# A change to a kernel

A Trainium2 kernel in raw Bass for eight cores. Each change is traced through the code before it is run; then its result is given, and at the end why.

## The inputs

From the reference program:

~~~python
D_MODEL = 1024
BATCH = 1
SEQ = 2048
DEPTH = 1
D_CONV = D_MODEL
CONV_WIDTH = 3
HEAD_DIM = 64
N_HEADS = D_MODEL // HEAD_DIM
N_KV_HEADS = 2
GROUP = N_HEADS // N_KV_HEADS
D_ATTN = N_HEADS * HEAD_DIM
D_KV = N_KV_HEADS * HEAD_DIM
WINDOW = 128
BLOCK = WINDOW
ROPE_THETA = 10000.0
RMS_EPS = 1e-6
SPLITS = (D_CONV, D_CONV, D_CONV, D_CONV, D_ATTN, D_KV, D_KV, D_ATTN, D_MODEL, D_MODEL)
D_IN = int(sum(SPLITS))
SPLIT_IDX = [int(s) for s in np.cumsum(SPLITS)[:-1]]
kernel_name = "hybrid_shortconv_swa_sink_gated_merge"
_drawn_inputs = setup_inputs
def setup_inputs(seed: int = 0) -> dict:
    key = jax.random.key(seed)
    ks = jax.random.split(key, 10)
    f32 = jnp.float32
    x = jax.random.normal(ks[0], (BATCH, SEQ, D_MODEL), f32)
    g_pre = 1.0 + 0.05 * jax.random.normal(ks[1], (DEPTH, D_MODEL), f32)
    g_post = 1.0 + 0.05 * jax.random.normal(ks[2], (DEPTH, D_MODEL), f32)
    w_in = jax.random.normal(ks[3], (DEPTH, D_MODEL, D_IN), f32) * D_MODEL ** -0.5
    w_conv = jax.random.normal(ks[4], (DEPTH, CONV_WIDTH, D_CONV), f32) * CONV_WIDTH ** -0.5
    sinks = 0.5 * jax.random.normal(ks[5], (DEPTH, N_HEADS), f32)
    w_proj_conv = jax.random.normal(ks[6], (DEPTH, D_CONV, D_MODEL), f32) * D_CONV ** -0.5
    w_proj_attn = jax.random.normal(ks[7], (DEPTH, D_ATTN, D_MODEL), f32) * D_ATTN ** -0.5
    w_out = jax.random.normal(ks[8], (DEPTH, D_MODEL, D_MODEL), f32) * D_MODEL ** -0.5
    return {"x": x, "g_pre": g_pre, "g_post": g_post, "w_in": w_in, "w_conv": w_conv,
            "sinks": sinks, "w_proj_conv": w_proj_conv, "w_proj_attn": w_proj_attn, "w_out": w_out}
def setup_inputs(seed=0):
    import zlib
    import numpy as np
    out = dict(_drawn_inputs(seed))
    spreads = {}
    factors = {'sinks': 8.0}
    for name, (base, spread) in spreads.items():
        noise = np.random.default_rng([zlib.crc32(name.encode()), seed]).standard_normal(out[name].shape)
        drawn = base * np.exp(spread * noise) if base else spread * noise
        out[name] = __import__('jax').numpy.asarray(drawn.astype(out[name].dtype))
    for name, factor in factors.items():
        out[name] = (out[name] * factor).astype(out[name].dtype)
    return out
~~~

## The kernel

This version passes the check below. Parts that the changes do not touch are left out, as marked.

~~~python
from contextlib import ExitStack
import numpy as np
import concourse.bass as bass
from concourse import mybir
F32 = mybir.dt.float32
F32R = mybir.dt.float32r
ACT = mybir.ActivationFunctionType
ALU = mybir.AluOpType
P = 128
CORES = 8
SEQ, D = 2048, 1024
KT = D // P
T = SEQ // CORES
TT = T // P
HALO = P
TILES = TT + 1
HEADS, HD, KVH = 16, 64, 2
UNIT_HEADS = 4
BLOCKS = TT
STEPS = HEADS // UNIT_HEADS * BLOCKS
EPS = 1e-6
MASKED = -1e30
TAPS = 3
HALF = 512
COLS = 1024
KV, Q, CONV, ZA, GATES, YAB, Y, UNITS = 0, 2, 10, 42, 50, 66, 82, 90
SLABS = KT // 2
Y_ORDER = [(0, 0), (0, 1), (1, 0), (1, 1), (0, 2), (0, 3), (1, 2), (1, 3)]
RAW_PAIRS = 3
BUFS = 5
AHEAD = 4
RING = 4
USE_KV, USE_Q = 0, TILES
USE_CONV = USE_Q + 2 * TT
USE_ZA = USE_CONV + 4 * KT
USE_GATES = USE_ZA + KT // 2
USE_YAB = USE_GATES + 4 * TT
USE_MERGED = USE_YAB + 4 * TT
def scores_after(step):
    return CONV + 2 + 4 * step
def build(nc, x, weights, g_pre, g_post, w_conv, sinks, tables, masks, out):
    ctx = ExitStack()
    with ctx:
        def sbuf(name, shape, dtype=F32):
            return ctx.enter_context(nc.sbuf_tensor(name, shape, dtype))
        def sem(name):
            return ctx.enter_context(nc.semaphore(name))
        def f32(ap):
            return ap.bitcast(F32)
        w_raw = sbuf("w_raw", [P, RAW_PAIRS, 2, COLS])
        w_hi = sbuf("w_hi", [P, BUFS, COLS], F32R)
        w_lo = sbuf("w_lo", [P, BUFS, COLS], F32R)
        h_hi = sbuf("h_hi", [P, KT, HALO + T], F32R)
        h_lo = sbuf("h_lo", [P, KT, HALO + T], F32R)
        x_rows = sbuf("x_rows", [P, TT, D])
        qu = sbuf("qu", [P, HEADS, T], F32R)
        kk = sbuf("kk", [P, KVH, 2, HALO + T], F32R)
        vv = sbuf("vv", [P, TILES, KVH, 2 * HD], F32R)
        ua_hi = sbuf("ua_hi", [P, KT, T], F32R)
        ua_lo = sbuf("ua_lo", [P, KT, T], F32R)
        conv = sbuf("conv", [P, KT, T])
        zc = sbuf("zc", [P, KT, T])
        att = sbuf("att", [P, KT, T])
        gates = sbuf("gates", [P, 2, TT, D])
        prob = sbuf("prob", [P, 2, UNIT_HEADS, 2 * P])
        pt_hi = sbuf("pt_hi", [P, 2, UNIT_HEADS, P], F32R)
        pt_lo = sbuf("pt_lo", [P, 2, UNIT_HEADS, P], F32R)
        otmp = sbuf("otmp", [P, 2, P])
        conv_c = sbuf("conv_c", [P, 2, T + 2])
        conv_u = sbuf("conv_u", [P, T + 2])
        conv_y = sbuf("conv_y", [P, T])
        rope = sbuf("rope", [P, TILES, 2, HD])
        mask = sbuf("mask", [P, BLOCKS + 1, 2 * P])
        ident = sbuf("ident", [P, P])
        taps = sbuf("taps", [P, KT, TAPS])
        sink = sbuf("sink", [P, HEADS])
        rowmax = sbuf("rowmax", [P, 2, UNIT_HEADS])
        negmax = sbuf("negmax", [P, 2, UNIT_HEADS])
        sinkd = sbuf("sinkd", [P, 2, UNIT_HEADS])
        rowsum = sbuf("rowsum", [P, 2, UNIT_HEADS])
        denom = sbuf("denom", [P, 2, UNIT_HEADS])
        rden = sbuf("rden", [P, 2, UNIT_HEADS])
        x_mean = sbuf("x_mean", [P, TILES])
        x_rstd = sbuf("x_rstd", [P, TILES])
        y_mean = sbuf("y_mean", [P, 2, TT])
        y_left = sbuf("y_left", [P, TT])
        y_rstd = sbuf("y_rstd", [P, TT])
        eps = sbuf("eps", [P, 1])
        power = sbuf("power", [P, 1])
        gpre_cols = sbuf("gpre_cols", [P, KT])
        carrier = sbuf("carrier", [P, 1])
        flat_gates = gates[:, :, :, :].rearrange("p m t d -> p (m t) d")
        x_normed_rows = flat_gates[:, 0:TILES, :]
        za_sig = gates[:, 1, 1, :].rearrange("p (a n) -> p a n", a=2)
        gpre_wide = prob[:, 0, :, :].rearrange("p h k -> p (h k)").rearrange("p (c n) -> p c n", n=P)
        gpost = prob[:, 1, :, :].rearrange("p h k -> p (h k)")
        halo_rows = zc[:, 0:SLABS, :].rearrange("p a n -> p (a n)")
        y_rows = zc[:, :, :].rearrange("p (t a) n -> p t (a n)", t=TT)
        att_rows = att[:, :, :].rearrange("p (r a) n -> p r (a n)", a=2)
        conv_rows = conv[:, :, :].rearrange("p (r a) n -> p r (a n)", a=2)
        rotated_q = [att_rows[:, 0, :], att_rows[:, 1, :], conv_rows[:, 2, :], conv_rows[:, 3, :]]
        rotated_k, rotate_tmp = att_rows[:, 3, :], att_rows[:, 2, :]
        ub_hi, ub_lo = qu[:, 0:KT, :], qu[:, KT:2 * KT, :]
        m_hi, m_lo = h_hi[:, :, 0:T], h_lo[:, :, 0:T]
        pt_hi_flat, pt_lo_flat = (a[:, :, :, :].rearrange("p s h n -> p (s h n)") for a in (pt_hi, pt_lo))
        zeros = qu[:, 0:2, :]
        def input_rows(t):
            return halo_rows if t == 0 else x_rows[:, t - 1, :]
        ring_ps = ctx.enter_context(nc.psum_tensor("ring_ps", [P, RING, HALF], F32))
        side_ps = ctx.enter_context(nc.psum_tensor("side_ps", [P, 4, HALF], F32))
        s_ps = side_ps[:, 0:2, :].rearrange("p k n -> p (k n)").rearrange("p (h k) -> p h k", h=UNIT_HEADS)
        pt_flat, q_flat, o_flat = side_ps[:, 0:2, :].rearrange("p k n -> p (k n)"), side_ps[:, 2, :], side_ps[:, 3, :]
        pt_ps = pt_flat.rearrange("p (s h n) -> p s h n", s=2, h=UNIT_HEADS)
        q_ps = q_flat.rearrange("p (c n) -> p c n", n=P)
        o_ps = o_flat.rearrange("p (h n) -> p h n", h=UNIT_HEADS)
        k_ps = o_flat[:, 0:TILES * P].rearrange("p (t n) -> p t n", n=P)
        m_ps = [[q_ps, o_ps], [ring_ps[:, (USE_MERGED + t) % RING, :].rearrange("p (c n) -> p c n", n=P)
                               for t in range(TT)]]
        def rows_ps(t):
            first = 2 * (t % 2)
            return side_ps[:, first:first + 2, :].rearrange("p k n -> p (k n)").rearrange("p (c n) -> p c n", n=P)
        gpre = ring_ps[:, RING - 2:RING, :].rearrange("p k n -> p (k n)")
        def bank(use):
            return ring_ps[:, use % RING, :]
        def y_bank(half, t):
            return side_ps[:, TT * half + t, :]
        x_loaded = [sem(f"x_loaded{t}") for t in range(TILES)]
        gpre_loaded = sem("gpre_loaded")
        ident_loaded = sem("ident_loaded")
# ... lines 130 to 152 left out
        k_hi_ready = sem("k_hi_ready")
        k_ready = sem("k_ready")
        q_transposed = sem("q_transposed")
        q_hi_ready = sem("q_hi_ready")
        q_ready = sem("q_ready")
        scores_ready = sem("scores_ready")
        scores_used = sem("scores_used")
        negmax_ready = sem("negmax_ready")
        exp_done = sem("exp_done")
        denom_ready = sem("denom_ready")
        rden_ready = sem("rden_ready")
        probs_ready = sem("probs_ready")
        pt_transposed = sem("pt_transposed")
        pt_hi_ready = sem("pt_hi_ready")
        pt_lo_ready = sem("pt_lo_ready")
        o_ready = sem("o_ready")
        o_moved = sem("o_moved")
        o_added = sem("o_added")
        conv_c_ready = sem("conv_c_ready")
        tap_done = sem("tap_done")
        conv_gated = sem("conv_gated")
        z_sig = sem("z_sig")
        ua_mixed = sem("ua_mixed")
        ua_hi_ready = sem("ua_hi_ready")
        ua_ready = sem("ua_ready")
        za_sig_ready = sem("za_sig_ready")
        ub_gated = sem("ub_gated")
        ub_hi_ready = sem("ub_hi_ready")
        ub_ready = sem("ub_ready")
        merged = sem("merged")
        m_transposed = sem("m_transposed")
        m_hi_ready = sem("m_hi_ready")
        m_ready = sem("m_ready")
        y_ready = sem("y_ready")
        y_mean_ready = sem("y_mean_ready")
        squares_summed = sem("squares_summed")
        y_left_ready = sem("y_left_ready")
        y_rstd_ready = sem("y_rstd_ready")
        y_gained = sem("y_gained")
        y_summed = sem("y_summed")
        out_stored = sem("out_stored")
        N_CONSTS = 4 * 16
        def token_cols(t):
            return slice(t * P, (t + 1) * P)
        def own_cols(t):
            return slice(HALO + t * P, HALO + (t + 1) * P)
        block = ctx.enter_context(nc.Block())
        @block.sync
        def _(sp):
            def load_pair(pair):
                sp.dma_start(w_raw[:, pair % RAW_PAIRS, :, :], weights[pair].rearrange("p (a n) -> p a n", a=2))\
                    .then_inc(w_loaded[pair % RAW_PAIRS], 16)
            def load_x(t):
                sp.dma_start(input_rows(t), x[t * P:(t + 1) * P, :]).then_inc(x_loaded[t], 16)
            load_x(0)
            sp.dma_start(gpre_cols[:, :], g_pre).then_inc(gpre_loaded, 16)
            sp.dma_start(ident[:, :], masks[:, 0:P]).then_inc(ident_loaded, 16)
            for unit in range(KV, Q):
                sp.dma_start(w_raw[:, 0, unit, :], weights[0, :, unit * COLS:(unit + 1) * COLS])\
                    .then_inc(kv_loaded[unit], 16)
                load_x(unit + 1)
            load_pair(1)
            sp.dma_start(rope[:, :, :, :], tables.rearrange("p (t a d) -> p t a d", t=TILES, a=2))\
                .then_inc(consts_loaded, 16)
            sp.dma_start(mask[:, :, :], masks[:, P:].rearrange("p (b k) -> p b k", b=BLOCKS + 1))\
                .then_inc(consts_loaded, 16)
            sp.dma_start(taps[:, :, :], w_conv).then_inc(consts_loaded, 16)
            sp.dma_start(sink[:, :], sinks.broadcast_to([P, HEADS])).then_inc(consts_loaded, 16)
            load_pair(2)
            for pair in range(RAW_PAIRS, UNITS // 2):
                sp.wait_ge(w_lo_ready, 2 * (pair - RAW_PAIRS) + 2)
                load_pair(pair)
            sp.wait_ge(pt_transposed, STEPS)
            sp.dma_start(gpost, g_post.broadcast_to([P, D])).then_inc(gpost_loaded, 16)
            for t in range(TT):
                for half in range(2):
                    cols = slice(half * HALF, (half + 1) * HALF)
                    sp.wait_ge(y_summed, 2 * t + half + 1)
                    sp.dma_start(out[t * P:(t + 1) * P, cols], y_rows[:, t, cols]).then_inc(out_stored, 16)
            sp.wait_ge(out_stored, TT * 2 * 16)
        @block.tensor
        def _(pe):
            def wait_weights(unit):
                pe.wait_ge(w_lo_ready, unit + 1)
            def parts(unit, k_tiles):
                return [w[:, unit % BUFS, :].rearrange("p (a n) -> p a n", a=k_tiles) for w in (w_hi, w_lo)]
            def wait_bank(use):
                if use >= RING:
                    pe.wait_ge(bank_free[use % RING], use // RING)
            def feature_unit(unit, dst, cols):
                wait_weights(unit)
                hi, lo = parts(unit, KT)
                for kt in range(KT):
                    for n, (w, moving) in enumerate(((lo, h_hi), (hi, h_lo), (hi, h_hi))):
                        ins = nc.tensor.matmul(dst, w[:, kt, :], moving[:, kt, cols],
                                               start=kt == 0 and n == 0, stop=kt == KT - 1 and n == 2)
                ins.then_inc(unit_done, 1)
            def slab(unit, s, t, dst, a_hi, a_lo, cols):
                hi, lo = parts(unit, 2)
                for a in range(2):
                    kt = 2 * s + a
                    for n, (left, w) in enumerate(((a_lo, hi), (a_hi, lo), (a_hi, hi))):
                        ins = nc.tensor.matmul(dst, left[:, kt, cols], w[:, a, :],
                                               start=kt == 0 and n == 0, stop=kt == KT - 1 and n == 2)
                return ins
            def slab_unit(unit, s, use, a_hi, a_lo, cols_of):
                wait_weights(unit)
                for t in range(TT):
                    if s == 0:
                        wait_bank(use + t)
                    ins = slab(unit, s, t, bank(use + t), a_hi, a_lo, cols_of(t))
                ins.then_inc(unit_done, 1)
            def warm_up(count):
                for _ in range(count):
                    nc.tensor.matmul(bank(USE_KV), zeros[:, 0, 0:P], zeros.rearrange("p a n -> p (a n)"),
                                     start=True, stop=True)
            def spread_gain():
                pe.wait_ge(ident_loaded, 16)
                pe.wait_ge(gpre_widened, 1)
                for c in range(KT):
                    ins = nc.tensor.transpose(gpre[:, c * P:(c + 1) * P], gpre_wide[:, c, :], ident[:, :])
                ins.then_inc(gpre_ready, 1)
            def transpose_h(t, half):
                pe.wait_ge(x_normed, 2 * t + half + 1)
                if t >= 2:
                    pe.wait_ge(h_ready, 2 * (t - 2) + half + 1)
                for c in range(half * SLABS, (half + 1) * SLABS):
                    ins = nc.tensor.transpose(rows_ps(t)[:, c, :], x_normed_rows[:, t, c * P:(c + 1) * P], ident[:, :])
                ins.then_inc(h_transposed, 1)
            def kv_tile(t, unit):
# ... lines 283 to 298 left out
                if unit == Q - 1:
                    ins.then_inc(kv_ready, 1)
                elif t == TILES - 1:
                    ins.then_inc(unit_done, 1)
            def transpose_k():
                pe.wait_ge(roped, TILES)
                for t in range(TILES):
                    ins = nc.tensor.transpose(k_ps[:, t, :], rotated_k[:, token_cols(t)], ident[:, :])
                ins.then_inc(k_transposed, 1)
            def transpose_q(n):
                pe.wait_ge(roped, TILES + n + 1)
                if n > 0:
                    pe.wait_ge(q_ready, n)
                for c in range(HALF // P):
                    ins = nc.tensor.transpose(q_ps[:, c, :], rotated_q[n][:, c * P:(c + 1) * P], ident[:, :])
                ins.then_inc(q_transposed, 1)
# ... lines 315 to 328 left out
            def transpose_p(u):
                pe.wait_ge(probs_ready, u + 1)
                pe.wait_ge(scores_used, min(u + 2, STEPS))
                if u > 0:
                    pe.wait_ge(pt_lo_ready, u)
                for side in range(2):
                    for head in range(UNIT_HEADS):
                        ins = nc.tensor.transpose(pt_ps[:, side, head, :], prob[:, u % 2, head, side * P:(side + 1) * P],
                                                  ident[:, :])
                ins.then_inc(pt_transposed, 1)
            def values(u):
                g, b = divmod(u, BLOCKS)
                pe.wait_ge(pt_lo_ready, u + 1)
                if u == 0:
                    for t in range(TILES):
                        pe.wait_ge(bank_free[(USE_KV + t) % RING], 1)
                if u > 0:
# ... lines 346 to 351 left out
            def attention(unit):
                for u in range(STEPS):
                    behind = unit - scores_after(u)
                    if behind == 6:
                        transpose_p(u)
                    if behind == 9:
                        values(u)
                    if behind == 0:
                        scores(u)
            def transpose_merged(half, t):
                pe.wait_ge(merged, TT * half + t + 1)
                if half == 0 and t == 0:
                    pe.wait_ge(q_ready, 2 * TT)
                if half == 0 and t == 1:
                    pe.wait_ge(o_added, STEPS)
                if half == 1:
                    wait_bank(USE_MERGED + t)
                for c in range(HALF // P):
                    ins = nc.tensor.transpose(m_ps[half][t][:, c, :],
                                              gates[:, 0, t, half * HALF + c * P:half * HALF + (c + 1) * P], ident[:, :])
                ins.then_inc(m_transposed, 1)
# ... lines 373 to 376 left out
            for half in range(2):
                transpose_h(0, half)
            for t in range(TILES):
                kv_tile(t, 0)
                if t + 1 < TILES:
                    for half in range(2):
                        transpose_h(t + 1, half)
# ... lines 384 to 391 left out
            for unit in range(CONV, ZA):
# ... lines 393 to 395 left out
                before = 2 if which < 2 else 0
                feature_unit(unit, bank(use)[:, 0:T + before], slice(HALO - before, HALO + T))
                if unit in (CONV + 2, CONV + 3):
                    transpose_q(TT + unit - CONV - 2)
                attention(unit)
            for unit in range(ZA, GATES):
                pair, k = divmod(unit - ZA, 2)
                if k == 0:
                    wait_bank(USE_ZA + pair)
                feature_unit(unit, bank(USE_ZA + pair)[:, k * T:(k + 1) * T], slice(HALO, HALO + T))
                attention(unit)
            for unit in range(GATES, YAB):
# ... lines 408 to 419 left out
            def output_slab(unit, t):
                half, s = Y_ORDER[unit - Y]
                return slab(unit, s, t, y_bank(half, t), m_hi, m_lo, token_cols(t))
            for unit in range(Y, UNITS - 2):
# ... lines 424 to 426 left out
                for t in range(TT):
                    ins = output_slab(unit, t)
                    if s == SLABS - 1:
                        ins.then_inc(y_ready, 1)
                if s < SLABS - 1:
                    ins.then_inc(unit_done, 1)
                if unit in (Y + 1, Y + 2):
                    transpose_merged(1, unit - Y - 1)
            for t in range(TT):
                for unit in (UNITS - 2, UNITS - 1):
                    wait_weights(unit)
                    ins = output_slab(unit, t)
                ins.then_inc(y_ready, 1)
        @block.scalar
        def _(act):
            def copy(dst, src):
                return nc.scalar.activation(dst, src, ACT.Copy)
            def weights_hi(unit):
                if unit >= UNITS:
                    return
                pair = unit // 2
                if pair == 0:
                    act.wait_ge(kv_loaded[unit], 16)
                else:
                    act.wait_ge(w_loaded[pair % RAW_PAIRS], 16 * (pair // RAW_PAIRS + (pair % RAW_PAIRS > 0)))
                wait_unit(unit - BUFS)
                copy(w_hi[:, unit % BUFS, :], w_raw[:, pair % RAW_PAIRS, unit % 2, :]).then_inc(w_hi_ready, 1)
            def wait_unit(unit):
                if unit < 0:
                    return
                if unit == Q - 1:
                    act.wait_ge(kv_ready, TILES)
                else:
                    act.wait_ge(unit_done, unit + 1 - (unit > Q - 1))
            def input_squares(t):
                act.wait_ge(x_loaded[t], 16)
                nc.scalar.activation(x_normed_rows[:, t, :], input_rows(t), ACT.Square, scale=D ** -0.5,
                                     accum_out=x_mean[:, t:t + 1]).then_inc(x_mean_ready, 1)
            def input_hi(t, half):
                act.wait_ge(h_transposed, 2 * t + half + 1)
                tiles = slice(half * SLABS, (half + 1) * SLABS)
                copy(h_hi[:, tiles, token_cols(t)], rows_ps(t)[:, tiles, :]).then_inc(h_hi_ready, 1)
            def v_hi(t):
                act.wait_ge(kv_ready, t + 1)
                copy(vv[:, t, :, 0:HD], bank(USE_KV + t)[:, KVH * HD:2 * KVH * HD].rearrange("p (g d) -> p g d", g=KVH))\
                    .then_inc(v_hi_ready, 1)
            def k_hi():
                act.wait_ge(k_transposed, 1)
                for g in range(KVH):
                    for half in range(2):
                        ins = copy(kk[HD * half:HD * (half + 1), g, 0, :].rearrange("p (t n) -> p t n", n=P),
                                   k_ps[HD * g:HD * (g + 1), :, :])
                ins.then_inc(k_hi_ready, 1)
            def q_hi(n):
                half, t = divmod(n, TT)
                act.wait_ge(q_transposed, n + 1)
                first = half * KT
                copy(qu[0:HD, first:first + KT:2, token_cols(t)], q_ps[0:HD, :, :])
                copy(qu[HD:P, first + 1:first + KT:2, token_cols(t)], q_ps[HD:P, :, :]).then_inc(q_hi_ready, 1)
            def exps(u):
                k = u % 2
                act.wait_ge(negmax_ready, u + 1)
                for head in range(UNIT_HEADS):
                    nc.scalar.activation(prob[:, k, head, :], prob[:, k, head, :], ACT.Exp,
                                         bias=negmax[:, k, head:head + 1], accum_out=rowsum[:, k, head:head + 1])
                nc.scalar.activation(sinkd[:, k, :], sinkd[:, k, :], ACT.Exp).then_inc(exp_done, 1)
            def normalise(u):
                k = u % 2
                act.wait_ge(rden_ready, u + 1)
                for head in range(UNIT_HEADS):
                    ins = nc.scalar.activation(prob[:, k, head, :], prob[:, k, head, :], ACT.Copy,
                                               scale=rden[:, k, head:head + 1])
                ins.then_inc(probs_ready, 1)
            def probs_hi(u):
                act.wait_ge(pt_transposed, u + 1)
                if u > 0:
                    act.wait_ge(o_ready, u)
                copy(pt_hi_flat, pt_flat).then_inc(pt_hi_ready, 1)
            def move_o(u):
                act.wait_ge(o_ready, u + 1)
                if u > 0:
                    act.wait_ge(o_added, u)
                copy(otmp[0:HD, :, :], o_ps[HD:P, 0:UNIT_HEADS:2, :])
                copy(otmp[HD:P, :, :], o_ps[0:HD, 1:UNIT_HEADS:2, :]).then_inc(o_moved, 1)
            def conv_evacuate(unit):
                c, which = divmod(unit - CONV, 4)
                use = USE_CONV + unit - CONV
                if which == 0:
                    wait_unit(unit)
                    if c >= 2:
                        act.wait_ge(tap_done, TAPS * (c - 1))
                    copy(conv_c[:, c % 2, :], bank(use)[:, 0:T + 2]).then_inc(bank_free[use % RING], 1)
                if which == 3:
                    wait_unit(unit)
                    copy(zc[:, c, :], bank(use)[:, 0:T]).then_inc(bank_free[use % RING], 1)
            def za_sigmoid(pair):
                wait_unit(ZA + 2 * pair + 1)
                if pair >= 2:
                    act.wait_ge(ub_gated, pair - 1)
                nc.scalar.activation(za_sig[:, pair % 2, :], bank(USE_ZA + pair), ACT.Sigmoid).then_inc(za_sig_ready, 1)
            def attention_hi(pair):
                act.wait_ge(ub_gated, pair + 1)
                copy(ub_hi[:, 2 * pair:2 * pair + 2, :], att[:, 2 * pair:2 * pair + 2, :]).then_inc(ub_hi_ready, 1)
            def z_sigmoid(pair):
                act.wait_ge(conv_gated, 2 * pair + 2)
                nc.scalar.activation(zc[:, 2 * pair:2 * pair + 2, :], zc[:, 2 * pair:2 * pair + 2, :], ACT.Sigmoid)\
                    .then_inc(z_sig, 1)
            def conv_hi(pair):
                act.wait_ge(ua_mixed, pair + 1)
                copy(ua_hi[:, 2 * pair:2 * pair + 2, :], conv[:, 2 * pair:2 * pair + 2, :]).then_inc(ua_hi_ready, 1)
            def gate_sigmoids(group):
                half, m = divmod(group, 2)
                wait_unit(GATES + SLABS * (group + 1) - 1)
                if group == 1:
                    act.wait_ge(ub_gated, SLABS)
                for t in range(TT):
                    use = USE_GATES + TT * group + t
                    nc.scalar.activation(gates[:, m, t, half * HALF:(half + 1) * HALF], bank(use), ACT.Sigmoid)\
                        .then_inc(bank_free[use % RING], 1)
            def merged_hi(half, t):
                act.wait_ge(m_transposed, TT * half + t + 1)
                copy(m_hi[:, half * SLABS:(half + 1) * SLABS, token_cols(t)], m_ps[half][t]).then_inc(m_hi_ready, 1)
            def y_square(half, t):
                n = TT * half + t
                act.wait_ge(y_ready, n + 1)
                nc.scalar.activation(conv_rows[:, n, :], y_bank(half, t), ACT.Square, scale=D ** -0.5,
                                     accum_out=y_mean[:, half, t:t + 1]).then_inc(y_mean_ready, 1)
            input_squares(0)
            weights_hi(0)
            input_squares(1)
            input_hi(0, 0)
            input_hi(0, 1)
            weights_hi(1)
            input_squares(2)
            input_hi(1, 0)
            input_hi(1, 1)
            weights_hi(2)
            input_hi(2, 0)
            input_hi(2, 1)
            for unit in range(3, BUFS):
                weights_hi(unit)
            for t in range(TILES):
                v_hi(t)
            weights_hi(BUFS)
            for now in range(Q, UNITS):
                last = now - 1
                if now in (CONV - 1, CONV):
                    q_hi(now - CONV + 1)
                if now in (CONV + 3, CONV + 4):
                    q_hi(TT + now - CONV - 3)
                for u in range(STEPS):
                    behind = now - scores_after(u)
                    if behind == 4:
                        normalise(u)
                    if behind == 7:
                        probs_hi(u)
                if CONV <= last < ZA:
                    conv_evacuate(last)
                if ZA <= last < GATES and (last - ZA) % 2 == 1:
                    za_sigmoid((last - ZA) // 2)
                if GATES <= last < YAB and (last - GATES) % SLABS == SLABS - 1:
                    gate_sigmoids((last - GATES) // SLABS)
                if now in (Y + 2, Y + 3):
                    merged_hi(1, now - Y - 2)
                weights_hi(now + AHEAD)
                if now == Q + 3:
                    k_hi()
                for u in range(STEPS):
                    behind = now - scores_after(u)
                    if behind == 10:
                        move_o(u)
                    if behind == 2:
                        exps(u)
                if ZA + 3 <= now < GATES + 3 and (now - ZA) % 2 == 1:
                    attention_hi((now - ZA - 3) // 2)
                if GATES + 1 <= now < GATES + 1 + SLABS:
                    z_sigmoid(now - GATES - 1)
                if GATES + 2 <= now < GATES + 2 + SLABS:
                    conv_hi(now - GATES - 2)
                if now in (YAB + 2 * SLABS + 1, YAB + 2 * SLABS + 2):
                    merged_hi(0, now - YAB - 2 * SLABS - 1)
            for half in range(2):
                for t in range(TT):
                    y_square(half, t)
        @block.vector
        def _(dve):
            def mult(dst, a, b):
                return nc.vector.tensor_tensor(dst, a, b, ALU.mult)
            def minus(dst, a, b):
                return nc.vector.tensor_tensor(dst, a, b, ALU.subtract)
            def weights_lo(unit):
                if unit >= UNITS:
                    return
                dve.wait_ge(w_hi_ready, unit + 1)
                minus(w_lo[:, unit % BUFS, :], w_raw[:, unit // 2 % RAW_PAIRS, unit % 2, :],
                      f32(w_hi[:, unit % BUFS, :])).then_inc(w_lo_ready, 1)
            def wait_unit(unit):
                dve.wait_ge(unit_done, unit + 1 - (unit > Q - 1))
            def input_norm(t):
                dve.wait_ge(x_rstd_ready, t + 1)
                for half in range(2):
                    cols = slice(half * HALF, (half + 1) * HALF)
                    nc.vector.scalar_tensor_tensor(x_normed_rows[:, t, cols], input_rows(t)[:, cols],
                                                   x_rstd[:, t:t + 1], gpre[:, cols], ALU.mult, ALU.mult)\
                        .then_inc(x_normed, 1)
            def input_lo(t, half):
                dve.wait_ge(h_hi_ready, 2 * t + half + 1)
                tiles = slice(half * SLABS, (half + 1) * SLABS)
                minus(h_lo[:, tiles, token_cols(t)], rows_ps(t)[:, tiles, :], f32(h_hi[:, tiles, token_cols(t)]))\
                    .then_inc(h_ready, 1)
            def rotate(src, heads, t, dst, tmp, release):
                dst, tmp = (a.rearrange("p (h d) -> p h d", h=heads) for a in (dst, tmp))
                low, high = slice(0, HD // 2), slice(HD // 2, HD)
                def table(which, dims):
                    return rope[:, t, which, dims].unsqueeze(1).broadcast_to([P, heads, dims.stop - dims.start])
                mult(dst, src, table(0, slice(0, HD)))
                mult(tmp[:, :, low], src[:, :, high], table(1, low))
                mult(tmp[:, :, high], src[:, :, low], table(1, high)).then_inc(release, 1)
                return dst, tmp
            def k_and_v(t):
                dve.wait_ge(v_hi_ready, t + 1)
                both = bank(USE_KV + t)[:, 0:2 * KVH * HD].rearrange("p (m g d) -> p m g d", m=2, g=KVH)
                dst, tmp = rotate(both[:, 0, :, :], KVH, t, rotated_k[:, token_cols(t)], rotate_tmp[:, token_cols(t)],
                                  rope_parts)
                dve.wait_ge(rope_parts, t + 1)
                nc.vector.tensor_add(dst, dst, tmp).then_inc(roped, 1)
                minus(vv[:, t, :, HD:2 * HD], both[:, 1, :, :], f32(vv[:, t, :, 0:HD]))\
                    .then_inc(bank_free[(USE_KV + t) % RING], 1)
            def rotate_q(n):
                half, t = divmod(n, TT)
                use = USE_Q + n
                wait_unit(Q + SLABS * (half + 1) - 1)
                dve.wait_ge(roped, TILES + n)
                dst, tmp = rotate(bank(use).rearrange("p (h d) -> p h d", d=HD), HEADS // 2, 1 + t,
                                  rotated_q[n], rotate_tmp, bank_free[use % RING])
                dve.wait_ge(bank_free[use % RING], use // RING + 1)
                nc.vector.tensor_add(dst, dst, tmp).then_inc(roped, 1)
            def k_lo():
                dve.wait_ge(k_hi_ready, 1)
                for g in range(KVH):
                    own = slice(HD * g, HD * (g + 1))
                    for half in range(2):
                        ins = minus(kk[HD * half:HD * (half + 1), g, 1, :].rearrange("p (t n) -> p t n", n=P),
                                    k_ps[own, :, :], f32(kk[own, g, 0, :]).rearrange("p (t n) -> p t n", n=P))
                ins.then_inc(k_ready, 1)
            def q_lo(n):
                half, t = divmod(n, TT)
                dve.wait_ge(q_hi_ready, n + 1)
                even, odd = slice(half * KT, half * KT + KT, 2), slice(half * KT + 1, half * KT + KT, 2)
                minus(qu[HD:P, even, token_cols(t)], q_ps[0:HD, :, :], f32(qu[0:HD, even, token_cols(t)]))
                minus(qu[0:HD, odd, token_cols(t)], q_ps[HD:P, :, :], f32(qu[HD:P, odd, token_cols(t)]))\
                    .then_inc(q_ready, 1)
            def scale_scores(u):
                k, (g, b) = u % 2, divmod(u, BLOCKS)
                dve.wait_ge(scores_ready, u + 1)
                if u >= 2:
                    dve.wait_ge(pt_transposed, u - 1)
                nc.vector.memset(carrier[:, :], 0.0)
                for head in range(UNIT_HEADS):
                    n = UNIT_HEADS * g + head
                    ins = nc.vector.tensor_tensor_reduce(
                        out=prob[:, k, head, :], in0=s_ps[:, head, :], in1=mask[:, b, :],
                        scale=HD ** -0.5, scalar=sink[:, n:n + 1], op0=ALU.add, op1=ALU.max,
# ... lines 690 to 692 left out
                minus(sinkd[:, k, :], sink[:, UNIT_HEADS * g:UNIT_HEADS * (g + 1)], rowmax[:, k, :])
                nc.vector.tensor_scalar(negmax[:, k, :], rowmax[:, k, :], -1.0, None, ALU.mult).then_inc(negmax_ready, 1)
            def denominators(u):
                k = u % 2
                dve.wait_ge(exp_done, u + 1)
                nc.vector.tensor_add(denom[:, k, :], rowsum[:, k, :], sinkd[:, k, :]).then_inc(denom_ready, 1)
                dve.wait_ge(denom_ready, u + 1)
                nc.vector.reciprocal(rden[:, k, :], denom[:, k, :]).then_inc(rden_ready, 1)
            def probs_lo(u):
                dve.wait_ge(pt_hi_ready, u + 1)
                minus(pt_lo_flat, pt_flat, f32(pt_hi_flat)).then_inc(pt_lo_ready, 1)
            def add_o(u):
                g, b = divmod(u, BLOCKS)
                dve.wait_ge(o_moved, u + 1)
                tiles, cols = slice(2 * g, 2 * g + 2), token_cols(b)
                nc.vector.tensor_add(att[0:HD, tiles, cols], o_ps[0:HD, 0:UNIT_HEADS:2, :], otmp[0:HD, :, :])
                nc.vector.tensor_add(att[HD:P, tiles, cols], o_ps[HD:P, 1:UNIT_HEADS:2, :], otmp[HD:P, :, :])\
                    .then_inc(o_added, 1)
            def conv_step(unit):
# ... lines 712 to 714 left out
                if which == 1:
# ... lines 716 to 718 left out
                    dve.wait_ge(free, use // RING + 1)
                    nc.vector.tensor_scalar(conv_y[:, :], conv_u[:, 0:T], taps[:, c, 0:1], None, ALU.mult)\
                        .then_inc(tap_done, 1)
                    for tap in range(1, TAPS):
                        dve.wait_ge(tap_done, TAPS * c + tap)
                        nc.vector.scalar_tensor_tensor(conv_y[:, :], conv_u[:, tap:tap + T], taps[:, c, tap:tap + 1],
                                                       conv_y[:, :], ALU.mult, ALU.add).then_inc(tap_done, 1)
                if which == 2:
# ... lines 727 to 733 left out
            def conv_mix(pair):
                tiles = slice(2 * pair, 2 * pair + 2)
                dve.wait_ge(z_sig, pair + 1)
                mult(conv[:, tiles, :], conv[:, tiles, :], zc[:, tiles, :]).then_inc(ua_mixed, 1)
            def conv_lo(pair):
                tiles = slice(2 * pair, 2 * pair + 2)
                dve.wait_ge(ua_hi_ready, pair + 1)
                minus(ua_lo[:, tiles, :], conv[:, tiles, :], f32(ua_hi[:, tiles, :])).then_inc(ua_ready, 1)
            def attention_gate(pair):
                use, tiles = USE_ZA + pair, slice(2 * pair, 2 * pair + 2)
                dve.wait_ge(za_sig_ready, pair + 1)
                silu = za_sig[:, pair % 2, :]
                mult(silu, bank(use), silu).then_inc(bank_free[use % RING], 1)
                dve.wait_ge(bank_free[use % RING], use // RING + 1)
                dve.wait_ge(o_added, BLOCKS * (pair + 1))
                mult(att[:, tiles, :], att[:, tiles, :], silu.rearrange("p (a n) -> p a n", a=2)).then_inc(ub_gated, 1)
            def attention_lo(pair):
                tiles = slice(2 * pair, 2 * pair + 2)
                dve.wait_ge(ub_hi_ready, pair + 1)
                minus(ub_lo[:, tiles, :], att[:, tiles, :], f32(ub_hi[:, tiles, :])).then_inc(ub_ready, 1)
            def merge(group):
                half, m = divmod(group, 2)
                cols = slice(half * HALF, (half + 1) * HALF)
                wait_unit(YAB + SLABS * (group + 1) - 1)
                for t in range(TT):
                    use = USE_YAB + TT * group + t
                    gate = gates[:, m, t, cols]
                    mult(gate, bank(use), gate).then_inc(bank_free[use % RING], 1)
                if m == 1:
                    for t in range(TT):
                        use = USE_YAB + TT * group + t
                        dve.wait_ge(bank_free[use % RING], use // RING + 1)
                        nc.vector.tensor_add(gates[:, 0, t, cols], gates[:, 0, t, cols], gates[:, 1, t, cols])\
                            .then_inc(merged, 1)
            def merged_lo(half, t):
                tiles = slice(half * SLABS, (half + 1) * SLABS)
                dve.wait_ge(m_hi_ready, TT * half + t + 1)
                minus(m_lo[:, tiles, token_cols(t)], m_ps[half][t], f32(m_hi[:, tiles, token_cols(t)]))\
                    .then_inc(m_ready, 1)
            def y_gain(half, t):
                cols = slice(half * HALF, (half + 1) * HALF)
                dve.wait_ge(y_mean_ready, TT * half + t + 1)
                mult(y_rows[:, t, cols], y_bank(half, t), gpost[:, cols]).then_inc(y_gained, 1)
            def y_finish(t, half):
                cols = slice(half * HALF, (half + 1) * HALF)
                dve.wait_ge(y_rstd_ready, t + 1)
                dve.wait_ge(y_gained, TT * half + t + 1)
                nc.vector.scalar_tensor_tensor(y_rows[:, t, cols], y_rows[:, t, cols], y_rstd[:, t:t + 1],
                                               x_rows[:, t, cols], ALU.mult, ALU.add).then_inc(y_summed, 1)
            nc.vector.memset(zeros.bitcast(F32), 0.0).then_inc(zeros_set, 1)
            dve.wait_ge(gpre_loaded, 16)
            nc.vector.tensor_copy(gpre_wide, gpre_cols[:, :].unsqueeze(2).broadcast_to([P, KT, P]))\
                .then_inc(gpre_widened, 1)
            dve.wait_ge(gpre_ready, 1)
            for t in range(TILES):
                input_norm(t)
                for half in range(2):
                    input_lo(t, half)
                weights_lo(t)
            dve.wait_ge(consts_loaded, N_CONSTS)
            for t in range(TILES):
                k_and_v(t)
                weights_lo(TILES + t)
            for now in range(Q, UNITS):
                last = now - 1
                if now in (CONV - 1, CONV):
                    q_lo(now - CONV + 1)
                if now in (CONV + 3, CONV + 4):
                    q_lo(TT + now - CONV - 3)
                for u in range(STEPS):
                    if now - scores_after(u) == 7:
                        probs_lo(u)
                if now in (Y + 2, Y + 3):
                    merged_lo(1, now - Y - 2)
                weights_lo(now + AHEAD)
                if last in (Q + SLABS - 1, Q + 2 * SLABS - 1):
                    for t in range(TT):
                        rotate_q(TT * ((last - Q) // SLABS) + t)
                if now == Q + 3:
                    k_lo()
                if CONV <= last < ZA:
                    conv_step(last)
                for u in range(STEPS):
                    behind = now - scores_after(u)
                    if behind == 3:
                        denominators(u)
                    if behind == 10:
                        add_o(u)
                for u in range(STEPS):
                    behind = now - scores_after(u)
                    if behind == 1:
                        scale_scores(u)
                if ZA <= last < GATES and (last - ZA) % 2 == 1:
                    attention_gate((last - ZA) // 2)
                if ZA + 3 <= now < GATES + 3 and (now - ZA) % 2 == 1:
                    attention_lo((now - ZA - 3) // 2)
                if GATES + 1 <= now < GATES + 1 + SLABS:
                    conv_mix(now - GATES - 1)
                if GATES + 2 <= now < GATES + 2 + SLABS:
                    conv_lo(now - GATES - 2)
                if YAB <= last < Y and (last - YAB) % SLABS == SLABS - 1:
                    merge((last - YAB) // SLABS)
                if now in (YAB + 2 * SLABS + 1, YAB + 2 * SLABS + 2):
                    merged_lo(0, now - YAB - 2 * SLABS - 1)
            dve.wait_ge(gpost_loaded, 16)
            for t in range(TT):
                y_gain(0, t)
            for t in range(TT):
                y_gain(1, t)
                y_finish(t, 0)
                y_finish(t, 1)
        @block.gpsimd
        def _(pool):
            def inverse_root(count, dst, mean, rest, ready):
                nc.gpsimd.tensor_tensor(dst, mean, rest, ALU.add).then_inc(squares_summed, 1)
                pool.wait_ge(squares_summed, count)
                nc.gpsimd.tensor_tensor(dst, dst, power[:, :], ALU.pow).then_inc(ready, 1)
            def output_left(t):
                col = slice(t, t + 1)
                pool.wait_ge(y_mean_ready, t + 1)
                nc.gpsimd.tensor_tensor(y_left[:, col], y_mean[:, 0, col], eps[:, :], ALU.add)\
                    .then_inc(y_left_ready, 1)
            nc.gpsimd.memset(power[:, :], -0.5)
            nc.gpsimd.memset(eps[:, :], EPS).then_inc(root_consts_set, 1)
            pool.wait_ge(root_consts_set, 1)
            for t in range(TILES):
                pool.wait_ge(x_mean_ready, t + 1)
                inverse_root(t + 1, x_rstd[:, t:t + 1], x_mean[:, t:t + 1], eps[:, :], x_rstd_ready)
            for t in range(TT):
                output_left(t)
            for t in range(TT):
                pool.wait_ge(y_left_ready, t + 1)
                pool.wait_ge(y_mean_ready, TT + t + 1)
                inverse_root(TILES + t + 1, y_rstd[:, t:t + 1], y_mean[:, 1, t:t + 1], y_left[:, t:t + 1], y_rstd_ready)
def weight_units(w_in, w_proj_conv, w_proj_attn, w_out):
    widths = (D, D, D, D, D, KVH * HD, KVH * HD, D, D, D)
    ends = np.cumsum(widths)
    xc, bg, cg, zc, q, k, v, za, ga, gb = (w_in[:, e - w:e] for e, w in zip(ends, widths))
    def tiles(w, k_tiles):
        return w.reshape(KT // k_tiles, k_tiles, P, w.shape[1]).transpose(0, 2, 1, 3).reshape(KT // k_tiles, P, COLS)
    def halves(*ws):
        return [tiles(w[:, half * HALF:(half + 1) * HALF], 2) for half in range(2) for w in ws]
    units = [tiles(np.concatenate([k, v], axis=1), SLABS)] + halves(q)
    for c in range(KT):
        units += [tiles(w[:, c * P:(c + 1) * P], KT) for w in (cg, xc, bg, zc)]
    units += [tiles(za[:, c * P:(c + 1) * P], KT) for c in range(KT)]
    units += halves(ga, gb) + halves(w_proj_conv, w_proj_attn)
    left, right = halves(w_out)
    units.append(np.stack([(left, right)[half][s] for half, s in Y_ORDER]))
    units = np.concatenate(units)
    return np.ascontiguousarray(units.reshape(UNITS // 2, 2, P, COLS).transpose(0, 2, 1, 3)
                                .reshape(UNITS // 2, P, 2 * COLS))
def rope_tables(core):
    inv = (10000.0 ** (-np.arange(0, HD, 2, dtype=np.float32) / np.float32(HD))).astype(np.float32)
    positions = np.arange(core * T - HALO, (core + 1) * T).astype(np.float32)
    angle = (positions[:, None] * inv[None, :]).astype(np.float32).astype(np.float64)
    cos, sin = np.cos(angle), np.sin(angle)
    both = np.concatenate([cos, cos, -sin, sin], axis=1).astype(np.float32)
    return np.ascontiguousarray(both.reshape(TILES, P, 2 * 2 * HD // 2).transpose(1, 0, 2).reshape(P, -1))
def mask_table(core):
    qi, kj = np.arange(P)[:, None], np.arange(P)[None, :]
    previous = np.where(kj > qi, 0.0, MASKED)
    own = np.where(kj <= qi, 0.0, MASKED)
    first = np.full((P, P), MASKED) if core == 0 else previous
    sides = (previous.T == 0, own.T == 0)
    return np.concatenate([np.eye(P), first, own, previous, own, *sides], axis=1).astype(np.float32)
def kernel(x, g_pre, g_post, w_in, w_conv, sinks, w_proj_conv, w_proj_attn, w_out):
    import concourse.bacc as bacc
    from concourse.bass_utils import run_bass_kernel_spmd
    rows = np.concatenate([np.zeros((HALO, D), np.float32), np.asarray(x)[0]])
    shared = {
# ... lines 905 to 913 left out
    args = [nc.dram_tensor(name, a.shape, F32, kind="ExternalInput").ap() for name, a in per_core[0].items()]
    out = nc.dram_tensor("out", (T, D), F32, kind="ExternalOutput").ap()
# ... lines 916 to 919 left out
~~~

## The check

Each version is built for the chip and then run in the instruction-level simulator with its race detector on. The run must end, and the outputs must be finite and agree with the reference within bounds. A version can fail by a data race, a semaphore race, a deadlock, NaN or inf, wrong values, a read of memory that it has not written, or a refusal by the build. The simulator fills memory that was never written with NaN and refuses most reads of bytes that still belong to an earlier tile.

## Change 1, to the kernel above

~~~diff
--- before.py
+++ after.py
@@ -84,6 +84,7 @@
         x_rstd = sbuf("x_rstd", [P, TILES])
         y_mean = sbuf("y_mean", [P, 2, TT])
         y_left = sbuf("y_left", [P, TT])
+        y_root = sbuf("y_root", [P, TT])
         y_rstd = sbuf("y_rstd", [P, TT])
         eps = sbuf("eps", [P, 1])
         power = sbuf("power", [P, 1])
@@ -187,6 +188,7 @@
         y_mean_ready = sem("y_mean_ready")
         squares_summed = sem("squares_summed")
         y_left_ready = sem("y_left_ready")
+        y_root_ready = sem("y_root_ready")
         y_rstd_ready = sem("y_rstd_ready")
         y_gained = sem("y_gained")
         y_summed = sem("y_summed")
@@ -551,6 +553,12 @@
                 act.wait_ge(y_ready, n + 1)
                 nc.scalar.activation(conv_rows[:, n, :], y_bank(half, t), ACT.Square, scale=D ** -0.5,
                                      accum_out=y_mean[:, half, t:t + 1]).then_inc(y_mean_ready, 1)
+            def root_of_output(t):
+                col = slice(t, t + 1)
+                act.wait_ge(y_mean_ready, TT + t + 1)
+                act.wait_ge(y_left_ready, t + 1)
+                nc.scalar.activation(y_root[:, col], y_mean[:, 1, col], ACT.Sqrt, bias=y_left[:, col])\
+                    .then_inc(y_root_ready, 1)
             input_squares(0)
             weights_hi(0)
             input_squares(1)
@@ -605,9 +613,12 @@
                     conv_hi(now - GATES - 2)
                 if now in (YAB + 2 * SLABS + 1, YAB + 2 * SLABS + 2):
                     merged_hi(0, now - YAB - 2 * SLABS - 1)
-            for half in range(2):
-                for t in range(TT):
-                    y_square(half, t)
+            for t in range(TT):
+                y_square(0, t)
+            nc.scalar.activation(y_root[:, :], x_rstd[:, 0:TT], ACT.Sqrt)
+            for t in range(TT):
+                y_square(1, t)
+                root_of_output(t)
         @block.vector
         def _(dve):
             def mult(dst, a, b):
@@ -772,8 +783,11 @@
                     .then_inc(m_ready, 1)
             def y_gain(half, t):
                 cols = slice(half * HALF, (half + 1) * HALF)
-                dve.wait_ge(y_mean_ready, TT * half + t + 1)
+                dve.wait_ge(y_ready, TT * half + t + 1)
                 mult(y_rows[:, t, cols], y_bank(half, t), gpost[:, cols]).then_inc(y_gained, 1)
+            def y_root_inverse(t):
+                dve.wait_ge(y_root_ready, t + 1)
+                nc.vector.reciprocal(y_rstd[:, t:t + 1], y_root[:, t:t + 1]).then_inc(y_rstd_ready, 1)
             def y_finish(t, half):
                 cols = slice(half * HALF, (half + 1) * HALF)
                 dve.wait_ge(y_rstd_ready, t + 1)
@@ -840,6 +854,7 @@
                 y_gain(0, t)
             for t in range(TT):
                 y_gain(1, t)
+                y_root_inverse(t)
                 y_finish(t, 0)
                 y_finish(t, 1)
         @block.gpsimd
@@ -861,10 +876,6 @@
                 inverse_root(t + 1, x_rstd[:, t:t + 1], x_mean[:, t:t + 1], eps[:, :], x_rstd_ready)
             for t in range(TT):
                 output_left(t)
-            for t in range(TT):
-                pool.wait_ge(y_left_ready, t + 1)
-                pool.wait_ge(y_mean_ready, TT + t + 1)
-                inverse_root(TILES + t + 1, y_rstd[:, t:t + 1], y_mean[:, 1, t:t + 1], y_left[:, t:t + 1], y_rstd_ready)
 def weight_units(w_in, w_proj_conv, w_proj_attn, w_out):
     widths = (D, D, D, D, D, KVH * HD, KVH * HD, D, D, D)
     ends = np.cumsum(widths)
~~~

### Trace

1. Hunks in order.
 - New SBUF tensor `y_root` [P, TT] (8 bytes per partition).
 - New semaphore `y_root_ready`.
 - New `root_of_output(t)` on ScalarE: waits on `y_mean_ready` and `y_left_ready`, reads `y_mean[:, 1, col]` and `y_left[:, col]`, writes `y_root[:, col]`.
 - ScalarE tail: squares of half 0, an early `Sqrt` from `x_rstd[:, 0:TT]` into all of `y_root`, then square and root alternating for half 1.
 - VectorE `y_gain`: its wait moves from `y_mean_ready` to `y_ready`. New `y_root_inverse` writes `y_rstd` and increments `y_rstd_ready`.
 - VectorE tail: `y_root_inverse(t)` goes between `y_gain(1, t)` and `y_finish(t, 0)`.
 - GpSimd: the final loop with its two waits and `inverse_root` goes.

2. Space. Large tensors: `w_raw` 24576, `w_hi` and `w_lo` 40960, `h_hi` and `h_lo` 24576, `x_rows` 8192, `qu` 16384, `kk` 6144, `vv` 3072, `ua` pair 16384, `conv`, `zc`, `att` 24576, `gates` 16384, `prob` 8192, `pt` pair 8192, `otmp` 1024: 198656. Then `conv_c` 2064, `conv_u` 1032, `conv_y` 1024, `rope` 1536, `mask` 3072, `ident` 512: 207896. The small ones add 452: 208348. With `y_root` the sum is 208356 bytes against about 208 KiB. Rounding about twenty small tensors up to 32 bytes adds some hundreds of bytes, which still fits.

3. `y_root` writes. The early `Sqrt` writes columns 0 and 1 with no increment; `root_of_output(0)` later writes column 0. Is this an unordered write after write? Between them runs `y_square(1, 0)`, which increments `y_mean_ready` to TT + 0 + 1 = 3, and `root_of_output(0)` waits for 3. The ScalarE queue is strict FIFO by the Trainium skill's PSUM page, so that completion stands behind the early instruction. For t=1 the wait is for 4, from `y_square(1, 1)`. VectorE reads only after `y_root_ready` 1 or 2, both from the later roots. This closes.

4. Source of the early `Sqrt`: are `x_rstd[:, 0:2]` written and visible to ScalarE? GpSimd writes them and increments `x_rstd_ready`; VectorE `input_norm(t)` waits `x_rstd_ready, t + 1` and increments `x_normed`; PE `transpose_h` waits on that and increments `h_transposed`; ScalarE `input_hi(t, half)` waits on that. The chain covers columns 0 and 1 long before the tail. The values are positive inverse roots, so `Sqrt` gives finite numbers, overwritten later.

5. Semaphore counts. `y_mean_ready` is still incremented only by ScalarE, in the order (0,0), (0,1), (1,0), (1,1). GpSimd `output_left(0)` waits 1 and `output_left(1)` waits 2. `root_of_output(0)` waits `y_left_ready` 1, the second waits 2; GpSimd is the only incrementer. `squares_summed` now ends at TILES = 3, which `inverse_root(3, ...)` waits for. `y_rstd_ready` now has one incrementer, VectorE: 1 then 2. No wait can be met by another engine's increment.

6. Deadlock question: VectorE `y_root_inverse(0)` needs `y_root_ready` 1, so ScalarE `y_square(1, 0)`, so `y_ready` 3. PE increments `y_ready` at `Y_ORDER` index 5, (0, 3), twice, and then once per t in the last loop. Those last two units need `w_lo_ready` 89 and 90. `weights_lo(now + AHEAD)` with now = 85 is unit 89, issued well before the VectorE tail, and likewise on ScalarE. ScalarE `root_of_output(0)` also needs GpSimd `output_left(0)`, which depends only on `y_mean_ready` 1. No cycle.

7. Numbers. `func(scale * in + bias)` with bias `y_left` = mean of half 0 + EPS gives sqrt(total mean + EPS); `reciprocal` gives the inverse root formerly made with `pow`. Operands are fp32 SBUF, bias is [P, 1] per column; ScalarE and VectorE may access all of them. The skill's ScalarE page recommends exactly `Sqrt` and a VectorE reciprocal over `Rsqrt`. `y_finish(0, 0)` waits `y_rstd_ready` 1 on its own engine, so the read after write is guarded.

8. `y_gain` data. Its write target `y_rows` is a view of `zc`. The last ScalarE writes to `zc` are `z_sigmoid`; `conv_mix` waits `z_sig` on VectorE, so those are ordered. `gpost` is guarded by `gpost_loaded`. PE's final matmul into the bank is covered by `y_ready, TT * half + t + 1`. So the bytes read are final and written.

9. The removed `y_mean_ready` wait in `y_gain`: what else did it order? `y_square(half, t)` runs
 `act.wait_ge(y_ready, n + 1)` and reads `y_bank(half, t)`; its completion gave `y_mean_ready` n + 1, and only then did VectorE read the same `y_bank(half, t)`. Now `y_gain` runs `dve.wait_ge(y_ready, TT * half + t + 1)` and reads it too. First trip, half 0, t=0: both wait for `y_ready` 1 and both read `side_ps[:, 0, :]`, all 128 partitions, 512 columns. Half 0, t=1: both wait for 2, bank index 1. Half 1: waits 3 and 4, bank indices 2 and 3. Is there another edge between the two engines?

10. Search for that edge. On VectorE before `y_gain(0, 0)` stand `gpost_loaded` and the loop to now = 89, which last needs `w_hi_ready` 90 and `merged_lo(1, 1)`. On ScalarE before `y_square(0, 0)` stand the same loop's instructions. Nothing in VectorE's program before `y_gain(0, 0)` follows `y_square(0, 0)`, and ScalarE waits on nothing from `y_gained`. For `y_gain(1, 0)` the neighbours before it are `y_gain(0, 0)` and `y_gain(0, 1)`, which also no longer wait on ScalarE. `y_gain(1, 1)` comes after `y_finish(0, 1)`, hence after `y_root_ready` 1, but that precedes `y_square(1, 1)`. All four pairs are unordered, and released by the same increment.

11. Does a pair of reads matter? The Trainium skill's PSUM page states that ScalarE and VectorE accessing one bank in the same 32-partition quadrant at once raises `PSUM_COLLISION`, reads against reads included, with wrong data mostly returned. Each pair here is whole bank against whole bank. Elsewhere the printed code orders such reads: `input_lo` waits `h_hi_ready`, `k_and_v` waits `v_hi_ready`, `probs_lo` waits `pt_hi_ready`, `add_o` waits `o_moved`, `merged_lo` waits `m_hi_ready`. The tail pair loses its counterpart.

12. Weighing. The new root path, its counts, its space and its values all close. The remaining fault is the PSUM bank conflict between `y_square` and `y_gain`, met first on bank index 0 and present on every schedule as a missing order. The bytes are only read, so a detector that ignores reads against reads would let it through with right values; that is the doubt. The forecast is an unordered pair of PSUM accesses reported at the first `y_gain`.

Verdict before the run: it fails with a data race (chance of passing: 30 in 100).

### Result

The version failed with a data race.

~~~text
PsumBankConflict: PSUM bank conflict (core 0): Activation READ(side_ps) and the earlier DVE READ(side_ps) both use PSUM bank 4, partitions 0-31, and nothing orders them: the earlier instruction is DVE instruction #360 and engine Activation is only synchronized with DVE instructions through #358.
Prior Instruction I-3448 : DVE TensorTensor wait:S[y_ready]>=1 out=[dt.float32@zc_set:[[2048, 128], [1, 512]]] in=[dt.float32@side_ps_set:[[2048, 128], [1, 512]], dt.float32@prob_set+1024:[[2048, 128], [1, 512]]] op=AluOpType.mult  update:S[y_gained]++1
Current Instruction I-2816 : ACT Activation wait:S[y_ready]>=1 out=[dt.float32@conv_set:[[2048, 128], [1, 512]], dt.float32@y_mean_set:[[4, 128], [1, 1]]] in=[dt.float32@side_ps_set:[[2048, 128], [1, 512]], 0, 0.03125, 0] func=ActivationFunctionType.Square  update:S[y_mean_ready]++1
~~~

## Trying a fix

Steps 9 to 11 found it. Bank 4 is `side_ps[:, 0, :]`, behind the four of `ring_ps`; the DVE multiply is `y_gain(0, 0)`, the Activation `y_square(0, 0)`, both released by `y_ready` 1. The `y_mean_ready` wait must return, which orders all four pairs.

~~~diff
--- before.py
+++ after.py
@@ -784,5 +784,5 @@
             def y_gain(half, t):
                 cols = slice(half * HALF, (half + 1) * HALF)
-                dve.wait_ge(y_ready, TT * half + t + 1)
+                dve.wait_ge(y_mean_ready, TT * half + t + 1)
                 mult(y_rows[:, t, cols], y_bank(half, t), gpost[:, cols]).then_inc(y_gained, 1)
             def y_root_inverse(t):
~~~

Each `y_gain` again follows the `y_square` on its bank, whose count from 1 to 4 is unique. ScalarE waits on nothing from the VectorE tail, so no cycle arises, and no space or increment is added. The new root path runs unchanged and could still hide a fault, such as the unsignalled early `Sqrt` into `y_root`; the wait for `y_mean_ready` 3 stands behind it. That risk is small. Chance of passing: 94 in 100.

The patched version passed the check.

The run confirms that one restored wait removes the conflict and that the new root path passes with it; the patched version was not run on a chip. It cures the fault: each `y_gain` starts after the `y_square` on its bank, as before the change. It gives up the overlap of those two reads and keeps the ScalarE `Sqrt`, the VectorE reciprocal and the shortened GpSimd tail.

## Why change 1 failed

The rule that decides the case stands in the Trainium skill's PSUM page: two engines may not access one bank and quadrant at once, reads against reads included. Before the change, VectorE waited on `y_mean_ready`, which `y_square` increments when it completes, so each bank had one reader at a time.

On a chip the outputs could be wrong too: the same page reports `PSUM_COLLISION`, status 1004, and mostly wrong data for colliding readers whose accesses overlap. This kernel was not run on a chip.

The trace in hindsight. The forecast was right, and by the true cause. Steps 9 to 11 decided it. The doubt in step 12, "a detector that ignores reads against reads", is settled: the message names two READs. Step 7 is false in the word "exactly": the ScalarE page names a VectorE reciprocal followed by a `Sqrt`, while the change takes the `Sqrt` first; the value meant is the same. Step 12 is off only in the place: the report came at ScalarE's first `y_square`, with the first `y_gain` as the earlier access.

To carry over. When a wait on another reader's completion is replaced by a wait on the producer, check whether the two engines now read the same PSUM bank and quadrant with nothing between them; two reads conflict there.
